# A change to a kernel

A Trainium2 kernel in raw Bass. Each change is traced through the code before it is run; then its result is given, and at the end why.

## The inputs

From the reference program:

~~~python
D_MODEL = 1024
BATCH = 1
SEQ = 512
DEPTH = 2
CHUNK = 64
N_A_LAYERS = DEPTH // 2
N_B_LAYERS = DEPTH - N_A_LAYERS
A_HEADS = 8
A_HEAD_K = 128
A_HEAD_V = 128
A_QK_WIDTH = A_HEADS * A_HEAD_K
A_V_WIDTH = A_HEADS * A_HEAD_V
A_CONV = 4
A_CONV_WIDTH = 2 * A_QK_WIDTH + A_V_WIDTH
A_IN_WIDTH = 2 * A_QK_WIDTH + 2 * A_V_WIDTH + 2 * A_HEADS
B_HEADS = 16
B_HEAD_DIM = 64
B_WIDTH = B_HEADS * B_HEAD_DIM
LEFT_CHUNKS = 8
BAND = (LEFT_CHUNKS + 1) * CHUNK
REL_CLIP = 256
FFN_DIM = 2816
FFN_CONV = 3
EPS = 1e-6
NEG_INF = -1e30
DEPTH_2 = 1
N_HEADS_SB = 8
HEAD_DIM_SB = 64
D_SB = N_HEADS_SB * HEAD_DIM_SB
N_GROUPS_SGU = 8
GROUP_DIM_SGU = 64
D_SGU = N_GROUPS_SGU * GROUP_DIM_SGU
SGU_CHUNK = 128
Q_BLOCK = 128
IN_WIDTHS = (D_SB, D_SB, D_SB, D_SB, D_SGU, D_SGU, D_SGU, D_MODEL, D_MODEL)
D_IN = 4 * D_SB + 3 * D_SGU + 2 * D_MODEL
_drawn_inputs = setup_inputs
def setup_inputs(seed=0):
    out = dict(first_inputs(seed))
    for name, value in second_inputs(seed + 1).items():
        if name != "x":
            out[name + "_2"] = value
    return out
def setup_inputs(seed=0):
    import zlib
    import numpy as np
    out = dict(_drawn_inputs(seed))
    spreads = {}
    factors = {'a_out_norm': 4.032,
     'kv_norm': 8.0,
     'b_norm': 8.0,
     'b_rel_bias': 5.647,
     'f_norm': 2.693,
     'f_conv_b': 5.509,
     'sgu_ln_g_2': 3.434,
     'sgu_ln_b_2': 3.077,
     'b_spatial_2': 2.938}
    for name, (base, spread) in spreads.items():
        noise = np.random.default_rng([zlib.crc32(name.encode()), seed]).standard_normal(out[name].shape)
        drawn = base * np.exp(spread * noise) if base else spread * noise
        out[name] = __import__('jax').numpy.asarray(drawn.astype(out[name].dtype))
    for name, factor in factors.items():
        out[name] = (out[name] * factor).astype(out[name].dtype)
    return out
~~~

## The kernel

This version passes the check below. Parts that the changes do not touch are left out, as marked.

~~~python
from contextlib import ExitStack
import concourse.bass as bass
from concourse import mybir
F32 = mybir.dt.float32
F32R = mybir.dt.float32r
ALU = mybir.AluOpType
ACT = mybir.ActivationFunctionType
AX_X = mybir.AxisListType.X
P = 128
S = 512
D = 1024
KD = D // P
NC = S // P
# ... lines 14 to 20 left out
EPS = 1e-6
# ... lines 22 to 28 left out
C_ID, C_ONE, C_CUM, C_SUF, C_M1, C_INCL2, C_NEGD, C_LEV = 0, 1, 2, 3, 4, 5, 7, 8
NCONST = C_LEV + len(LEVELS)
# ... lines 31 to 64 left out
        which = 0 if kc == 8 else 1
# ... lines 66 to 72 left out
def build(nc, xT, w8, w11, w_gates, consts, vecs, a_log, dt_bias, rel_flip, ln_gb, w_spat, b_spat, outT,
# ... lines 74 to 77 left out
    with ctx:
        top = [16512]
        LIMIT = 229344
        def sb(name, shape, dt=F32, at=None):
            size = 4
            for d in shape[1:]:
                size *= d
            size = (size + 31) // 32 * 32
            where = top[0] if at is None else at
            assert where + size <= LIMIT, (name, where + size - LIMIT)
            if at is None:
                top[0] = where + size
            return nc.alloc_sbuf_tensor_at(name, list(shape), dt, offset=where)
# ... lines 91 to 93 left out
            def sb(self, name, shape, dt=F32):
                size = 4
                for d in shape[1:]:
                    size *= d
                t = sb(name, shape, dt, at=self.at)
                self.at += (size + 31) // 32 * 32
                return t
        made = {}
        def ev(name):
            if name not in made:
                made[name] = ctx.enter_context(nc.semaphore(name))
            return made[name]
# ... lines 106 to 110 left out
        cst = sb("cst", [P, NCONST, P])
# ... lines 112 to 118 stand in the diff
        tmp_more = sb("tmp_more", [P, 2, S], at=LIMIT - 4 * S * 4)
# ... lines 120 to 129 left out
        o_hi = r.sb("o_hi", [P, HA, S], F32R)
# ... lines 131 to 137 stand in the diff
        crow = r.sb("crow", [P, S])
        brow = r.sb("brow", [P, S])
        ecrow = r.sb("ecrow", [P, S])
        dec = r.sb("dec", [P, NC, P])
        gates_at = r.at
        gd = r.sb("gd", [P, NC, 2, P])
# ... lines 144 to 149 stand in the diff
        vn = r.sb("vn", [P, NC, P])
# ... lines 151 to 165 left out
        sq_o = r.sb("sq_o", [P, S])
        ro = r.sb("ro", [P, S])
# ... lines 168 to 181 left out
        bias = r.sb("bias", [P, 2, S])
# ... lines 183 to 229 left out
        pa = ctx.enter_context(nc.psum_tensor("pa", [P, 2, S], F32))
        pb = ctx.enter_context(nc.psum_tensor("pb", [P, S], F32))
        pc = ctx.enter_context(nc.psum_tensor("pc", [P, S], F32))
        pd = ctx.enter_context(nc.psum_tensor("pd", [P, S], F32))
# ... lines 234 to 240 stand in the diff
        w_hi_ready, w_lo_ready = ev("w_hi_ready"), ev("w_lo_ready")
# ... lines 242 to 248 left out
        for name, after in zip(stages, stages[1:]):
            if st[name].slots == st[after].slots:
                st[name].follow = st[after]
        def normed(k):
            return tmp[:, k % 4, :] if k % 4 < 2 else tmp_more[:, k % 4 - 2, :]
        def bank(s, j):
            if s is st["stick_z"] and j >= 2:
                return [acc[:, 2, :], pa[:, 0, :]][j - 2]
# ... lines 257 to 259 left out
        def turned(ap, b):
# ... lines 261 to 266 stand in the diff
            if count > 1:
# ... lines 268 to 277 left out
        def _(sp):
# ... lines 279 to 284 left out
            for name in stages:
                s = st[name]
                if name == "delta":
# ... lines 288 to 294 left out
                    sp.dma_start(cst[:], consts).then_inc(ev("consts_landed"), 16)
# ... lines 296 to 356 left out
        def _(pool):
# ... lines 358 to 363 stand in the diff
            pool.dma_start(row_dram.rearrange("a r p -> r a p"), rows[:]).then_inc(ev("rows_stored"), 16)
# ... lines 365 to 372 left out
            pool.wait_ge(ev("bias_table"), 16)
# ... lines 374 to 380 stand in the diff
                pool.wait_ge(ev("ecrow_ready"), i)
                pool.wait_ge(ev("kb_ready"), i)
                load_rows(i)
            if "attn" in stages:
                pool.wait_ge(ev("bias_table"), 48)
                pool.wait_ge(acc_free, st["attn"].first)
                for n in range(2 * PAIRS):
# ... lines 388 to 391 left out
                    pool.dma_start(bias[:, n % 2, :], bias_dram[n, :, :]).then_inc(ev("bias_landed"), 16)
            if "stick" in stages:
                pool.wait_ge(acc_free, st["stick_z"].first)
                moved = ((slice(0, LAST), slice(0, LAST)), (slice(LAST, LAST + 1), slice(P - 1, P)), (slice(LAST + 1, P), slice(LAST, P - 1)))
                for to, of in moved:
                    pool.dma_start(order[to, 0:3, :], consts[of, C_SUF:C_NEGD + 1:2, :]).then_inc(ev("tables_landed"), 16)
# ... lines 398 to 405 left out
                for to, of in moved:
                    nc.gpsimd.tensor_copy(order[:, O_SUF, to], order[:, O_ROWS, of]).then_inc(ev("heads_zeroed"), 1)
# ... lines 408 to 426 left out
        def _(pe):
            mm = nc.tensor.matmul
            turn = nc.tensor.transpose
# ... lines 430 to 458 left out
            def strips(s, i, js, done, upto):
                while done < upto:
                    j, m0 = js[done // (3 * KD)], done % (3 * KD)
                    m1 = min(3 * KD, m0 + upto - done)
                    strip(s, i, j, m0, m1)
                    done += m1 - m0
            def norm(n):
                pe.wait_ge(ev("ssq_added"), KD * (n + 1))
                mm(pd[:], ones, ssq[:], start=True, stop=True).then_inc(ev("norm_sum"), 1)
# ... lines 468 to 471 left out
            pe.wait_ge(ev("zeroed"), 1)
# ... lines 473 to 475 left out
            for k in range(KD + 3):
                if k < KD:
# ... lines 478 to 482 left out
                    m = mm(acc[:, 2, :], wg_lo[:, k, :], xhi[:, k, :], start=False, stop=(k == KD - 1))
# ... lines 484 to 491 left out
            for t in range(NC):
                m = turn(pb[:, t * 16:(t + 1) * 16], sq[0:16, 0, t * P:t * P + P], cst[0:16, C_ID, 0:16])
# ... lines 494 to 497 left out
            mm(pb[:, 0:32], cst[:, C_CUM, :], gcols, start=True, stop=True)
            mm(pb[:, 32:64], ones, gcols, start=True, stop=True).then_inc(ev("gate_pe"), 1)
            tile(s, -1, 2, k0=6)
            pe.wait_ge(ev("gate_dve"), at(GATE_DVE, "cc_ready"))
            turn(pc[0:32, 0:P], cc[:].rearrange("p h t -> p (h t)"), ident)
# ... lines 503 to 513 stand in the diff
                    pe.wait_ge(acc_free, o.first)
                    pe.wait_ge(ready, count)
# ... lines 516 to 526 stand in the diff
                    m = turn(pb[:, t * P:t * P + P], kn[:, t * P:t * P + P], ident)
                m.then_inc(ev("k_turned"), 1)
            def turn_v(i):
                pe.wait_ge(ev("qkv_silu"), i * 3 + 3)
                for t in range(NC):
                    m = turn(pc[:, t * P:t * P + P], ys[:, 2, t * P:t * P + P], ident)
                m.then_inc(ev("v_turned"), 1)
            def gram(i):
                pe.wait_ge(ev("kb_ready"), i + 1)
                for t in range(NC):
# ... lines 537 to 548 stand in the diff
                done = 0
# ... lines 550 to 561 stand in the diff
                        strips(s, i, (2, 3), done, done + AFTER_X[n])
# ... lines 563 to 573 stand in the diff
                    else:
                        strips(s, i, (2, 3), done, done + AFTER_JOIN[n])
                        done += AFTER_JOIN[n]
            def delta(i, last, last_qkv=False):
                levels(i, last)
                done = [0]
                def fill(count):
                    if last:
                        upto = 10 + (done[0] + count) * 4 // (3 * KD)
                        out_pieces(st["a_out"], o_hi, o_lo, ev("o_lo_ready"), HA - 1, 10 + done[0] * 4 // (3 * KD), upto)
                    else:
                        strips(s, i + 1, (0, 1), done[0], done[0] + count)
                    done[0] += count
                if not last:
                    fill(BEFORE_STATE)
                pe.wait_ge(ev("tt_ready"), (i + 1) * (NL + 1))
                for t in range(NC):
                    q = slice(t * P, t * P + P)
                    if t > 0:
# ... lines 593 to 600 stand in the diff
                        mm(pc[:, q], tt[:, t, :], rr[:, t, :], start=True, stop=True).then_inc(ev("v_done"), 1)
# ... lines 602 to 608 stand in the diff
                    if t < NC - 1:
                        mm(pd[:, q], kend[:, t, :], vn[:, t, :], start=True, stop=True).then_inc(ev("s_done"), 1)
                    m = mm(acc[:, 2, q], vn[:, t, :], gd[:, t, 1, :], start=(t == 0), stop=True)
                    if t == NC - 1:
                        m.then_inc(ev("o_done"), 1)
                    if not last_qkv or done[0] + AFTER_S[t] <= 3 * KD:
                        fill(AFTER_S[t])
                if not last:
# ... lines 617 to 634 stand in the diff
            pe.wait_ge(ev("gate_act"), at(GATE_ACT, "ecl_ready"))
            turn_k(0)
# ... lines 637 to 645 stand in the diff
            delta(HA - 1, True)
# ... lines 647 to 681 left out
            def attention(n):
# ... lines 683 to 704 left out
                def fill(step, half):
                    done, upto = [min(whole, 3 * n + lead) for n in (step, step + 1)]
                    cut = min(whole, done + 2)
                    if done < whole:
                        dense(*((cut, upto) if half else (done, cut)))
                    elif half:
                        first = -(-(whole - lead) // 3)
                        next_dense(*((n - first) * 14 // (units + 3 - first) for n in (step, step + 1)))
# ... lines 713 to 717 left out
                def scores(u):
# ... lines 719 to 726 left out
                    mm(out, q, at_ks[:, e, 1, 0:(b + 1) * P], start=False, stop=True).then_inc(ev("scores_done"), 1)
# ... lines 728 to 848 left out
            def merge():
                s = st["merge"]
                def both_up(i, start=False):
# ... lines 852 to 859 left out
                    product(s, 2, pa[:, 0, :], yb_hi, yb_lo, 7 if start else 4, 8, x_at=-4, first=4).then_inc(acc_done, 1)
# ... lines 861 to 881 left out
            if "stick" in stages:
# ... lines 883 to 885 left out
                mm(pc[:], ones, ssq2, start=True, stop=True).then_inc(ev("norm2_sum"), 1)
# ... lines 887 to 909 left out
        def _(act):
# ... lines 911 to 928 left out
            def split_x(m, gain, hi, k):
                A(hi[:, k, :], h[:, k, :], ACT.Copy, scale=gain[:, k, :]).then_inc(ev("x_hi_ready"), 1)
# ... lines 931 to 939 left out
            def root(n):
                act.wait_ge(ev("norm_sum"), n + 1)
                A(rstd[:], pd[:], ACT.Ln, bias=eps_d, scale=1.0 / D).then_inc(ev("norm_ln"), 1)
                act.wait_ge(ev("norm_ln"), n + 1)
                A(rstd[:], rstd[:], ACT.Exp, scale=-0.5).then_inc(ev("rstd_ready"), 1)
            act.dma_start(wg[:], w_gates).then_inc(ev("wg_landed"), 16)
# ... lines 946 to 952 stand in the diff
            act.wait_ge(ev("gains_landed"), 16)
            for k in range(KD):
# ... lines 955 to 959 left out
                A(normed(k), h[:, k, :], ACT.Square).then_inc(ev("h_squared"), 1)
                if k == 0:
                    act.wait_ge(ev("wg_landed"), 16)
                    act.wait_ge(ev("zeroed"), 2)
# ... lines 964 to 972 left out
            def conv_newest(j, head, i):
                w = vec[:, V_ACONV + 32 * (j - 1):V_ACONV + 32 * j].rearrange("p (h t) -> p h t", t=4)
                act.wait_ge(acc_free, s.number(i, j) + 1)
# ... lines 976 to 987 stand in the diff
            act.wait_ge(ev("consts_landed"), 32)
            conv_newest(1, 0, -1)
            act.wait_ge(ev("gate_dve"), at(GATE_DVE, "gate_abs"))
            A(t1[:], t1[:], ACT.Exp, scale=-1.0).then_inc(ev("gate_act"), 1)
            act.wait_ge(ev("gate_act"), at(GATE_ACT, "gate_exp"))
            A(t1[:], t1[:], ACT.Ln, bias=1.0).then_inc(ev("gate_act"), 1)
            act.wait_ge(ev("gate_dve"), at(GATE_DVE, "kes_diff"))
            A(ecl[:].rearrange("p h t -> p (h t)"), pb[:, 32:64], ACT.Exp).then_inc(ev("gate_act"), 1)
# ... lines 996 to 998 left out
            silu(-1, 1)
# ... lines 1000 to 1011 stand in the diff
                act.wait_ge(ev("dec_exponent"), i + 1)
                A(dec[:], dec[:], ACT.Exp).then_inc(ev("dec_ready"), 1)
            def kend_of(i):
                act.wait_ge(ev("k_turned"), i + 1)
                for t in range(NC):
                    x = A(kend[:, t, :], pb[:, t * P:t * P + P], ACT.Copy, scale=kes[:, i, t:t + 1])
                x.then_inc(ev("kend_ready"), 1)
            def bv_of(i):
                act.wait_ge(ev("v_turned"), i + 1)
                for t in range(NC):
                    x = A(bv[:, t, :], pc[:, t * P:t * P + P], ACT.Copy, scale=beta[:, i, t:t + 1])
                x.then_inc(ev("bv_ready"), 1)
            def ecrow_of(i):
                act.wait_ge(ev("rows_landed"), i * 32 + 32)
                A(ecrow[:], crow[:], ACT.Exp).then_inc(ev("ecrow_ready"), 1)
            def delta(i, last, last_qkv=False):
# ... lines 1028 to 1036 left out
                A(ys[:, 3, :], ys[:, 3, :], ACT.Silu).then_inc(ev("z_silu"), 1)
                if not last:
# ... lines 1039 to 1045 stand in the diff
                        cast(s, i + 1, 1)
                def vn_of(t):
                    act.wait_ge(ev("v_done"), i * NC + (t + 1))
                    A(vn[:, t, :], pc[:, t * P:t * P + P], ACT.Copy).then_inc(ev("vn_ready"), 1)
# ... lines 1050 to 1054 left out
                if not last:
# ... lines 1056 to 1062 stand in the diff
                act.wait_ge(ev("o_done"), i + 1)
                A(sq_o[:], acc[:, 2, :], ACT.Square).then_inc(ev("o_squared"), 1)
                A(osb[:], acc[:, 2, :], ACT.Copy)
# ... lines 1066 to 1082 stand in the diff
            ecrow_of(0)
            tables("silu_and_others")
# ... lines 1085 to 1093 left out
            def residual(name, n, after=None, gain=None):
# ... lines 1095 to 1097 left out
                def body(i, last):
                    for j in range(s.n):
# ... lines 1100 to 1104 left out
                        if s.kc == KD or j % 2:
# ... lines 1106 to 1109 left out
                            A(tmp[:, m % 2, :], h[:, i * per + m, :], ACT.Square).then_inc(ev("h_squared"), 1)
# ... lines 1111 to 1120 left out
            def ffn(layer, n, after, gain):
# ... lines 1122 to 1125 left out
                def body(i, last):
                    for j in range(4):
# ... lines 1128 to 1132 left out
                        if g == 1:
                            act.wait_ge(ev("ffn_conv"), i * 4 + (2 * KF * layer + j))
                            A(fy[:, j - 1, :], fy[:, j - 1, :], ACT.Silu).then_inc(ev("gate_silu"), 1)
# ... lines 1136 to 1139 left out
            def attention():
# ... lines 1141 to 1148 left out
                def turned_v(i, e):
# ... lines 1150 to 1154 left out
                    A(at_vs[:, :, e, 0, :], chunks(acc[:, 2, :])[:, :, 64 * e:64 * e + 64], ACT.Copy).then_inc(ev("vt_hi_ready"), 1)
# ... lines 1156 to 1164 left out
                for step in range(units + 5):
                    i, r = step // 8, step % 8
                    if 7 <= step < units + 4 and step % 4 == 3:
# ... lines 1168 to 1172 left out
                        A(at_o[own, :], pd[64:P, :], ACT.Copy).then_inc(ev("at_o_steps"), 1)
# ... lines 1174 to 1178 left out
                    if 1 <= step < units + 1:
                        u, w = step - 1, ((step - 1) % 4 + 1) * P
                        act.wait_ge(ev("prob_rsum"), u + 1)
                        A(prob[:, u % 3, 0:w], prob[:, u % 3, 0:w], ACT.Copy, scale=psum_[:, u % 8:u % 8 + 1]).then_inc(ev("prob_ready"), 1)
                    if 2 <= step < units + 2:
# ... lines 1184 to 1187 left out
                        A(turned(pt_hi, b), chunks([pb, pc][u % 2][:])[:, 0:b + 1, :], ACT.Copy).then_inc(ev("pt_hi_ready"), 1)
# ... lines 1189 to 1209 left out
            def stick():
# ... lines 1211 to 1222 left out
                for step in range(units + 5):
                    i, v = step // 8, step % 8
                    if step < units:
# ... lines 1226 to 1228 left out
                        A(zs[:, e, g], pa[:, u % 2, 0:(4 - k) * P], ACT.Copy).then_inc(ev("zs_ready"), 1)
                    if 1 <= step < units + 1:
# ... lines 1231 to 1233 left out
                        A(sw[:, e, g], sw[:, e, g], ACT.Exp, scale=-1.0).then_inc(ev("z_exp"), 1)
                        act.wait_ge(ev("z_exp"), u + 1)
                        A(sw[:, e, g], sw[:, e, g], ACT.Ln, bias=1.0).then_inc(ev("z_ln"), 1)
# ... lines 1237 to 1249 left out
            def gating():
                s = st["sgu"]
                def body(i, last):
# ... lines 1253 to 1262 left out
                    A(gz[:], gz[:], ACT.Silu).then_inc(ev("gz_ready"), 1)
                    tables("natural_log_exp_and_others")
                    act.wait_ge(ev("var_ready"), i + 1)
                    A(var[:], var[:], ACT.Ln, bias=eps_d, scale=1.0 / 64).then_inc(ev("var_ln"), 1)
                    act.wait_ge(ev("var_ln"), i + 1)
                    A(var[:], var[:], ACT.Exp, scale=-0.5).then_inc(ev("rvar_ready"), 1)
# ... lines 1269 to 1309 left out
            if "stick" in stages:
                act.wait_ge(ev("norm_sum"), n + 1)
                A(rstd1, pd[:], ACT.Ln, bias=eps_d, scale=1.0 / D).then_inc(ev("norm_ln"), 1)
                act.wait_ge(ev("norm_ln"), n + 1)
                A(rstd[:], rstd1, ACT.Exp, scale=-1.0).then_inc(ev("norm2_act"), 1)
                act.wait_ge(ev("norm2_act"), at(NORM2_ACT, "rvar1_ready"))
                A(rstd1, rstd1, ACT.Exp, scale=-0.5).then_inc(ev("norm2_act"), 1)
                act.wait_ge(ev("var2_ready"), 1)
                A(rstd[:], rstd[:], ACT.Ln, bias=eps_d, scale=1.0 / D).then_inc(ev("norm2_act"), 1)
                act.wait_ge(ev("norm2_act"), at(NORM2_ACT, "norm2_ln"))
                A(rstd[:], rstd[:], ACT.Exp, scale=-0.5).then_inc(ev("norm2_act"), 1)
# ... lines 1321 to 1323 left out
                for j in range(4):
# ... lines 1325 to 1327 left out
                    A(sk_z[:, j, :], tmp[:, j % 2, :], ACT.Silu).then_inc(ev("sk_z_ready"), 1)
# ... lines 1329 to 1341 left out
        def _(dve):
            tt_ = nc.vector.tensor_tensor
            ts_ = nc.vector.tensor_scalar
            stt = nc.vector.scalar_tensor_tensor
# ... lines 1346 to 1348 left out
            def low_ahead(s, i, j, last):
                if j + s.slots < s.n:
                    low(s, i, j + s.slots)
                elif not last:
                    low(s, i + 1, j + s.slots - s.n)
                elif s.follow:
# ... lines 1355 to 1359 left out
            def split_x(m, gain, hi, lo, k):
                dve.wait_ge(ev("x_hi_ready"), k + (KD * m + 1))
                stt(lo[:, k, :], h[:, k, :], gain[:, k, :], hi[:, k, :].bitcast(F32), ALU.mult, ALU.subtract
                    ).then_inc(ev("x_lo_ready"), 1)
# ... lines 1364 to 1370 stand in the diff
            s = st["delta"]
            dve.wait_ge(ev("gains_landed"), 16)
            for k in range(KD):
                split_x(0, gains(G_A), xhi, xlo, k)
                if k == 0:
                    dve.wait_ge(ev("wg_hi_ready"), 1)
                    dve.wait_ge(ev("zeroed"), 3)
# ... lines 1378 to 1381 left out
                tt_(ssq[:], ssq[:], normed(k), ALU.add).then_inc(ev("ssq_added"), 1)
# ... lines 1383 to 1403 left out
            tt_(sq[0:16, 0, :], acc[0:16, 2, :], rstd[0:16, :], ALU.mult).then_inc(ev("gate_dve"), 1)
# ... lines 1405 to 1408 left out
            ts_(beta[:], t0[:], 1.0, None, ALU.add).then_inc(ev("gate_dve"), 1)
# ... lines 1410 to 1412 left out
            tt_(gg[:], gates[:, 8:16, :], dtb[:].unsqueeze(2).to_broadcast(hc), ALU.add).then_inc(ev("gate_dve"), 1)
            dve.wait_ge(ev("gate_dve"), at(GATE_DVE, "gate_sum"))
            stt(t1[:], gg[:], -1.0, gg[:], ALU.mult, ALU.max).then_inc(ev("gate_dve"), 1)
# ... lines 1416 to 1418 left out
            stt(gg[:], gg[:], 0.0, t1[:], ALU.max, ALU.add).then_inc(ev("gate_dve"), 1)
            dve.wait_ge(ev("gate_dve"), at(GATE_DVE, "gate_soft"))
            dve.wait_ge(ev("gate_act"), at(GATE_ACT, "alog_exp"))
            stt(gg[:], gg[:], -1.0, alog[:].unsqueeze(2).to_broadcast(hc), ALU.mult, ALU.mult).then_inc(ev("gate_dve"), 1)
# ... lines 1423 to 1425 left out
            nc.vector.tensor_copy(flat(cc), pb[:, 0:32]).then_inc(ev("gate_dve"), 1)
            dve.wait_ge(ev("gate_dve"), at(GATE_DVE, "cc_ready"))
            dve.wait_ge(ev("gate_dve"), at(GATE_DVE, "beta_ready"))
            tt_(flat(kes), pb[:, 32:64], flat(cc), ALU.subtract).then_inc(ev("gate_dve"), 1)
# ... lines 1430 to 1432 left out
            nc.vector.tensor_copy(rows[:].rearrange("r a p -> r (a p)"), pc[0:32, 0:2 * P]).then_inc(ev("gate_dve"), 1)
            dve.wait_ge(ev("gate_act"), at(GATE_ACT, "nbe_exp"))
            stt(nbe[:], nbe[:], -1.0, beta[:], ALU.mult, ALU.mult).then_inc(ev("gate_dve"), 1)
# ... lines 1436 to 1441 left out
            conv_older(-1, 3, 0)
# ... lines 1443 to 1451 stand in the diff
            def exponent(i):
                dve.wait_ge(ev("rows_landed"), i * 32 + 32)
                for t in range(NC):
                    x = ts_(dec[:, t, :], crow[:, t * P:t * P + P], cc[:, i, t:t + 1], 0.0, ALU.subtract, ALU.min)
                x.then_inc(ev("dec_exponent"), 1)
            def gram(i, after=None):
                dve.wait_ge(ev("dec_ready"), i + 1)
                if after is not None:
                    dve.wait_ge(ev("o_done"), after + 1)
# ... lines 1461 to 1480 stand in the diff
                        if gap in (0, 1):
# ... lines 1482 to 1495 left out
                    if gap == 10:
# ... lines 1497 to 1513 stand in the diff
                for t in range(NC):
                    q = slice(t * P, t * P + P)
                    if t > 0:
                        dve.wait_ge(ev("ks_done"), i * (NC - 1) + t)
                        stt(rr[:, t, :], pb[:, q], nbe[:, i, t:t + 1], bv[:, t, :], ALU.mult, ALU.add
# ... lines 1519 to 1522 left out
                        if t == 2 and not last and not last_qkv:
                            low(s, i + 1, 1)
                    if t < NC - 1:
                        dve.wait_ge(ev("s_done"), i * (NC - 1) + (t + 1))
                        if t == 0:
                            nc.vector.tensor_copy(state[:], pd[:, q]).then_inc(ev("state_ready"), 1)
                        else:
                            dve.wait_ge(ev("state_ready"), i * (NC - 1) + t)
                            stt(state[:], state[:], ecl[:, i, t:t + 1], pd[:, q], ALU.mult, ALU.add
                                ).then_inc(ev("state_ready"), 1)
                if not last:
                    unit_qk(i + 1)
# ... lines 1535 to 1547 stand in the diff
                dve.wait_ge(ev("o_hi_ready"), i + 1)
                tt_(o_lo[:, i, :], oy[:], o_hi[:, i, :].bitcast(F32), ALU.subtract).then_inc(ev("o_lo_ready"), 1)
            dve.wait_ge(ev("gate_dve"), at(GATE_DVE, "nbe_ready"))
            dve.wait_ge(ev("gate_act"), at(GATE_ACT, "ecl_ready"))
            unit_qk(0)
            exponent(0)
# ... lines 1554 to 1560 stand in the diff
            delta(HA - 2, False, True)
            delta(HA - 1, True)
            def residual(name, n, m_x=None, gain=None):
# ... lines 1564 to 1569 left out
                def body(i, last):
                    for j in range(s.n):
                        m = j if s.kc == KD else j // 2
                        if s.kc == KD or j % 2:
                            dve.wait_ge(acc_done, s.number(i, j) + 1)
                            tt_(h[:, i * per + m, :], h[:, i * per + m, :], acc[:, m % 2, :], ALU.add
# ... lines 1576 to 1581 left out
                        if s.kc == KD or j % 2:
# ... lines 1583 to 1586 left out
                            tt_(ssq[:], ssq[:], tmp[:, m % 2, :], ALU.add).then_inc(ev("ssq_added"), 1)
                            if twice:
                                dve.wait_ge(ev("hg_squared"), i * per + (m + 1))
                                tt_(ssq2, ssq2, tmp_more[:, 0, :], ALU.add).then_inc(ev("ssq2_added"), 1)
# ... lines 1591 to 1618 left out
            def attention(n):
                s = st["attn"]
                units = 8 * PAIRS
                def take(i, j):
                    dve.wait_ge(acc_done, s.number(i, j) + 1)
                    if j == 1:
                        stt(at_q, acc[:, 1, :], 0.125, rstd[:], ALU.mult, ALU.mult).then_inc(acc_free, 1)
# ... lines 1626 to 1650 left out
                for step in range(units + 5):
                    i, r = step // 8, step % 8
                    if step < units:
# ... lines 1654 to 1659 left out
                        nc.vector.tensor_tensor_reduce(prob[:, u % 3, 0:w], pa[:, u % 2, 0:w], bias[:, e, S - w:S], -1.0, TOP,
                                                       ALU.add, ALU.min, nmax[:, u % 8:u % 8 + 1]).then_inc(ev("biased"), 1)
# ... lines 1662 to 1670 left out
                    if 7 <= step < units + 4 and step % 4 == 3:
# ... lines 1672 to 1674 left out
                        tt_(at_o[own, :], pd[0:64, :], at_o[own, :], ALU.add).then_inc(ev("at_o_steps"), 1)
# ... lines 1676 to 1699 left out
            def stick():
# ... lines 1701 to 1720 left out
                for step in range(units + 5):
# ... lines 1722 to 1725 left out
                    if step < units:
# ... lines 1727 to 1729 left out
                        stt(sw[:, e, g], zs[:, e, g], -1.0, zs[:, e, g], ALU.mult, ALU.max).then_inc(ev("z_abs"), 1)
# ... lines 1731 to 1739 left out
                    if 1 <= step < units + 1:
# ... lines 1741 to 1743 left out
                        stt(sp[:, e, g], zs[:, e, g], 0.0, sw[:, e, g], ALU.max, ALU.add).then_inc(ev("sp_whole"), 1)
# ... lines 1745 to 1757 left out
                    if step >= 11 and v == 3:
                        n = step // 8 - 1
                        dve.wait_ge(ev("sk_o_done"), n + 1)
                        tt_(sk_o[:], pd[:], sk_z[:, n, :], ALU.mult).then_inc(ev("sk_o_ready"), 1)
# ... lines 1762 to 1765 left out
            def gating():
                s = st["sgu"]
                def body(i, last):
# ... lines 1769 to 1776 left out
                    nc.vector.tensor_reduce(mu[:], turned, AX_X, ALU.add).then_inc(ev("vnorm_step"), 1)
                    dve.wait_ge(ev("vnorm_step"), i * 6 + 1)
                    ts_(mu[:], mu[:], 1.0 / 64, None, ALU.mult).then_inc(ev("vnorm_step"), 1)
# ... lines 1780 to 1958 left out
~~~

## The check

Each version is built for the chip and then run in the instruction-level simulator with its race detector on. The run must end, and the outputs must be finite and agree with the reference within bounds. A version can fail by a data race, a semaphore race, a deadlock, NaN or inf, wrong values, a read of memory that it has not written, or a refusal by the build. The simulator fills memory that was never written with NaN and refuses most reads of bytes that still belong to an earlier tile. The race detector takes semaphore waits and drains, with what follows from them, as order. Queue order serves between TensorE's matmuls and transposes, except in the row-tile case below; on another engine it does not order a compute instruction's write after an earlier compute instruction's read, whatever the distance. It also counts as data races, when nothing orders them, two engines on one PSUM bank and 32-partition quadrant, reads included; two matmuls from different row tiles of one tiling mode into one bank and quadrant; and two Pool instructions in which different Q7 cores both read or both write the same 16 partitions, the cores being counted from each operand's start partition. A wait on an engine's compute instruction covers its earlier compute instructions. Most reads of SBUF or PSUM bytes last written under another tensor's name are refused, padding included.

## Change 1, to the kernel above

~~~diff
--- before.py
+++ after.py
@@ -112,7 +112,7 @@
         vec = sb("vec", [P, NVEC])
         ssq = sb("ssq", [P, S])
         rstd = sb("rstd", [P, S])
-        epst = sb("epst", [P, 1])
+        epst = sb("epst", [P, 2])
         begun = sb("begun", [P, 16])
         gain2 = sb("gain2", [P, KD])
         tmp = sb("tmp", [P, 2, S])
@@ -131,7 +131,8 @@
         o_lo = r.sb("o_lo", [P, HA, S], F32R)
         ys = r.sb("ys", [P, 4, S])
         sq = r.sb("sq", [P, 2, S])
-        rqk = r.sb("rqk", [P, 2, S])
+        rqk = r.sb("rqk", [P, S])
+        r.at += 3 * P * 4
         kq = r.sb("kq", [P, NC, 2, P])
         kn = r.sb("kn", [P, S])
         qe = r.sb("qe", [P, S])
@@ -144,6 +145,7 @@
         tn = r.sb("tn", [P, NC, P])
         tt = r.sb("tt", [P, NC, P])
         xm = r.sb("xm", [P, NC, P])
+        xm32 = r.sb("xm32", [P, NC, 32])
         kend = r.sb("kend", [P, NC, P])
         bv = r.sb("bv", [P, NC, P])
         rr = r.sb("rr", [P, NC, P])
@@ -234,7 +236,7 @@
         ext_dram = nc.dram_tensor("ext_dram", [2 * PAIRS, EXT], F32, kind="Internal").ap()
         bias_dram = nc.dram_tensor("bias_dram", [2 * PAIRS, P, S], F32, kind="Internal").ap()
         row_dram = nc.dram_tensor("row_dram", [2, HA * NC, P], F32, kind="Internal").ap()
-        eps_d = epst[:, 0:1]
+        eps_d, eps_q = epst[:, 0:1], epst[:, 1:2]
         ident = cst[:, C_ID, :]
         ones = cst[:, C_ONE, :]
         raw_landed = [ev(f"raw_landed{j}") for j in range(4)]
@@ -261,6 +263,8 @@
             return ap[:, b:4 * b + 1:3, :]
         def chunks(ap):
             return ap.rearrange("p (t q) -> p t q", t=NC)
+        def even_blocks(ap):
+            return ap.rearrange("p (g a c) -> p g a c", g=2, a=2)[:, :, 0, :]
         def over_chunks(ap):
             return ap.unsqueeze(1).to_broadcast([P, NC, P])
         def each(eng, count, body):
@@ -358,6 +362,7 @@
             nc.gpsimd.memset(rr[:], 0.0).then_inc(ev("zeroed"), 1)
             nc.gpsimd.memset(wg_hi[:].bitcast(F32), 0.0).then_inc(ev("zeroed"), 1)
             nc.gpsimd.memset(wg_lo[:].bitcast(F32), 0.0).then_inc(ev("zeroed"), 1)
+            nc.gpsimd.memset(xm32[:], 0.0).then_inc(ev("zeroed"), 1)
             pool.dma_start(relf[:], rel_flip).then_inc(ev("tables_landed"), 16)
             nc.gpsimd.memset(negs[:], NEG).then_inc(ev("zeroed"), 1)
             pool.wait_ge(ev("gate_dve"), at(GATE_DVE, "rows_ready"))
@@ -374,7 +379,7 @@
             pool.dma_start(bias_dram, bass.AP(ext_dram.tensor, P - 1, [[EXT, 2 * PAIRS], [-1, P], [1, S]])
                            ).then_inc(ev("bias_table"), 16)
             pool.wait_ge(ev("bias_table"), 32)
-            pool.wait_ge(ev("zeroed"), 4)
+            pool.wait_ge(ev("zeroed"), 5)
             pool.dma_start(bias_dram[:, 0:64, S - 64:S].rearrange("h p x -> p h x"),
                            negs[:].unsqueeze(1).to_broadcast([64, 2 * PAIRS, 64])).then_inc(ev("bias_table"), 16)
             with pool.Fori(1, HA) as i:
@@ -503,11 +508,11 @@
             turn(pc[0:32, P:2 * P], beta[:].rearrange("p h t -> p (h t)"), ident).then_inc(ev("gate_pe"), 1)
             tile(s, -1, 3)
             NL = len(LEVELS)
-            AFTER_X, AFTER_JOIN = [5, 5, 4, 4, 4, 4], [5, 5, 4, 4, 4, 0]
+            AFTER_X, AFTER_JOIN = [5, 5, 5, 5, 3, 3], [5, 5, 4, 4, 3, 1]
             OUT_X, OUT_JOIN = [(0, 0), (1, 2), (3, 4), (5, 6), (7, 8), (9, 10)], [(0, 1), (2, 3), (4, 5), (6, 7), (8, 9), (10, 10)]
             BEFORE_STATE = 4
             AFTER_V, AFTER_S, AFTER_KS = [3, 0, 3, 3], [3, 3, 3, 0], [0, 0, 3, 3]
-            AFTER_GRAM = 10
+            AFTER_GRAM = 20
             assert sum(AFTER_X) + sum(AFTER_JOIN) == 2 * 3 * KD
             def out_pieces(o, hi, lo, ready, count, done, upto):
                 if done == 0:
@@ -516,11 +521,9 @@
                 for c in range(done, upto):
                     j, k = c // (KD - 1), c % (KD - 1)
                     tile(o, 0, j, hi, lo, k0=k, k1=k + 1)
-            def sums_of(i, half):
-                pe.wait_ge(ev("qk_squared"), i + 1)
-                m = mm(pa[:, half, :], ones, sq[:, half, :], start=True, stop=True)
-                if half == 1:
-                    m.then_inc(ev("qk_sums"), 1)
+            def sums_of_k(i):
+                pe.wait_ge(ev("k_squared"), i + 1)
+                mm(pa[:, 1, :], ones, sq[:, 1, :], start=True, stop=True).then_inc(ev("k_sums"), 1)
             def turn_k(i):
                 pe.wait_ge(ev("kn_ready"), i + 1)
                 for t in range(NC):
@@ -537,12 +540,6 @@
                     m = mm(pa[:, t // 2, (t % 2) * 2 * P:(t % 2 + 1) * 2 * P], kn[:, t * P:t * P + P],
                            kq[:, t, :, :].rearrange("p a q -> p (a q)"), start=True, stop=True)
                 m.then_inc(ev("gram_done"), 1)
-            def first_turn(i):
-                pe.wait_ge(ev("tt_ready"), i * (NL + 1) + 1)
-                pe.wait_ge(ev("o_ln"), i + 1)
-                for t in range(NC):
-                    m = turn(pd[:, t * P:t * P + P], tt[:, t, :], ident)
-                m.then_inc(ev("tn_turned"), 1)
             def levels(i, last):
                 pe.wait_ge(ev("kend_ready"), i + 1)
                 pe.wait_ge(ev("bv_ready"), i + 1)
@@ -550,12 +547,13 @@
                 for n in range(NL):
                     pe.wait_ge(ev("tn_ready"), i * NL + (n + 1))
                     for t in range(NC):
-                        m = mm(pb[:, t * P:t * P + P], gd[:, t, 0, :], tn[:, t, :], start=True, stop=True)
+                        if n < NL - 2:
+                            m = mm(pb[:, t * P:t * P + P], gd[:, t, 0, :], tn[:, t, :], start=True, stop=True)
+                        elif n == NL - 2:
+                            m = mm(pb[0:96, t * 64:t * 64 + 64], gd[:, t, 0, 32:P], even_blocks(tn[:, t, :]), start=True, stop=True)
+                        else:
+                            m = mm(pb[0:64, t * 64:t * 64 + 64], gd[:, t, 0, 64:P], tn[:, t, 0:64], start=True, stop=True)
                     m.then_inc(ev("x_done"), 1)
-                    if n > 0:
-                        for t in range(NC):
-                            m = turn(pd[:, t * P:t * P + P], tn[:, t, :], ident)
-                        m.then_inc(ev("tn_turned"), 1)
                     if last:
                         out_pieces(st["a_out"], o_hi, o_lo, ev("o_lo_ready"), HA - 1, *OUT_X[n])
                     else:
@@ -563,11 +561,15 @@
                         done += AFTER_X[n]
                     pe.wait_ge(ev("xm_ready"), i * NL + (n + 1))
                     pe.wait_ge(ev("tt_ready"), i * (NL + 1) + (n + 1))
+                    if n == NL - 1:
+                        pe.wait_ge(ev("o_ln"), i + 1)
                     for t in range(NC):
-                        if n < NL - 1:
+                        if n < NL - 2:
                             m = mm(pc[:, t * P:t * P + P], tt[:, t, :], xm[:, t, :], start=True, stop=True)
+                        elif n == NL - 2:
+                            m = mm(pc[0:96, t * 32:t * 32 + 32], tt[:, t, 32:P], xm32[:, t, :], start=True, stop=True)
                         else:
-                            m = mm(pd[:, t * P:t * P + P], xm[:, t, :], tt[:, t, :], start=True, stop=True)
+                            m = mm(pd[0:64, t * 64:t * 64 + 64], xm[:, t, 0:64], tt[:, t, 64:P], start=True, stop=True)
                     m.then_inc(ev("join_done"), 1)
                     if last:
                         out_pieces(st["a_out"], o_hi, o_lo, ev("o_lo_ready"), HA - 1, *OUT_JOIN[n])
@@ -593,8 +595,6 @@
                         pe.wait_ge(ev("state_ready"), i * (NC - 1) + t)
                         mm(pb[:, q], kn[:, q], state[:], start=True, stop=True).then_inc(ev("ks_done"), 1)
                         mm(acc[:, 2, q], state[:], qe[:, q], start=True, stop=False)
-                        if t == 1 and not last:
-                            sums_of(i + 1, 0)
                         if not last_qkv or done[0] + AFTER_KS[t] <= 3 * KD:
                             fill(AFTER_KS[t])
                         pe.wait_ge(ev("r_ready"), i * (NC - 1) + t)
@@ -602,7 +602,7 @@
                     else:
                         mm(pc[:, q], tt[:, t, :], bv[:, t, :], start=True, stop=True).then_inc(ev("v_done"), 1)
                     if t == 1 and not last:
-                        sums_of(i + 1, 1)
+                        sums_of_k(i + 1)
                     if not last_qkv or done[0] + AFTER_V[t] <= 3 * KD:
                         fill(AFTER_V[t])
                     pe.wait_ge(ev("vn_ready"), i * NC + (t + 1))
@@ -617,18 +617,15 @@
                     turn_k(i + 1)
                     turn_v(i + 1)
                     gram(i + 1)
-                pe.wait_ge(ev("o_squared"), i + 1)
+                pe.wait_ge(ev("o_with_q"), i + 1)
                 mm(pd[:], ones, sq_o[:], start=True, stop=True).then_inc(ev("o_sums"), 1)
                 if not last:
                     if not last_qkv:
                         fill(AFTER_GRAM)
+                        fill(2 * 3 * KD - done[0])
                     elif done[0] < 3 * KD:
                         fill(3 * KD - done[0])
-                    first_turn(i + 1)
-                    if not last_qkv:
-                        fill(2 * 3 * KD - done[0])
-            sums_of(0, 0)
-            sums_of(0, 1)
+            sums_of_k(0)
             strips(s, 0, (0, 1), 0, 3 * KD)
             pe.wait_ge(ev("gate_dve"), at(GATE_DVE, "rows_ready"))
             pe.wait_ge(ev("gate_dve"), at(GATE_DVE, "kes_diff"))
@@ -637,9 +634,8 @@
             gram(0)
             strips(s, 0, (0, 1), 3 * KD, 3 * KD + 6)
             turn_v(0)
-            strips(s, 0, (0, 1), 3 * KD + 6, 2 * 3 * KD - 10)
-            first_turn(0)
-            strips(s, 0, (0, 1), 2 * 3 * KD - 10, 2 * 3 * KD)
+            strips(s, 0, (0, 1), 3 * KD + 6, 2 * 3 * KD)
+            pe.wait_ge(ev("zeroed"), 4)
             with pe.Fori(0, HA - 2) as i:
                 delta(i, False)
             delta(HA - 2, False, True)
@@ -946,7 +942,7 @@
             act.dma_start(alog[:], a_log.partition_broadcast(P)).then_inc(ev("gates_landed"), 16)
             act.dma_start(dtb[:], dt_bias.partition_broadcast(P)).then_inc(ev("gates_landed"), 16)
             tables("natural_log_exp_and_others")
-            act.wait_ge(ev("eps_ready"), 1)
+            act.wait_ge(ev("eps_ready"), 2)
             for n, name in enumerate(FROM_ONE_ACT):
                 A(begun[:, 8 + n:9 + n], eps_d, ACT.Copy).then_inc(ev(name), 1)
             s = st["delta"]
@@ -976,12 +972,20 @@
                 A(ys[:, j - 1, :], tmp[:, j % 2, :], ACT.Copy, scale=w[:, head, 3:4]).then_inc(ev("conv_newest"), 1)
             def silu(i, j):
                 act.wait_ge(ev("conv_done"), i * 3 + (3 + j))
-                A(ys[:, j - 1, :], ys[:, j - 1, :], ACT.Silu).then_inc(ev("qkv_silu"), 1)
-            def square_qk(i):
-                act.wait_ge(ev("qkv_silu"), i * 3 + 4)
-                A(sq[:, 0, :], ys[:, 0, :], ACT.Square)
+                if j == 1 and not (isinstance(i, int) and i < 0):
+                    act.wait_ge(ev("gram_done"), i + 1)
+                    act.wait_ge(ev("qe_ready"), i + 1)
+                    act.wait_ge(ev("q_squared"), i + 1)
+                A(kq[:, :, 1, :] if j == 1 else ys[:, j - 1, :], chunks(ys[:, 0, :]) if j == 1 else ys[:, j - 1, :], ACT.Silu
+                  ).then_inc(ev("qkv_silu"), 1)
+            def square_k(i):
                 act.wait_ge(ev("qkv_silu"), i * 3 + 5)
-                A(sq[:, 1, :], ys[:, 1, :], ACT.Square).then_inc(ev("qk_squared"), 1)
+                A(sq[:, 1, :], ys[:, 1, :], ACT.Square).then_inc(ev("k_squared"), 1)
+            def square_q(i):
+                act.wait_ge(ev("qkv_silu"), i * 3 + 1)
+                if not (isinstance(i, int) and i == 0):
+                    act.wait_ge(ev("o_with_q"), i)
+                A(chunks(sq[:, 0, :]), kq[:, :, 1, :], ACT.Square, scale=EPS ** 0.5 * P).then_inc(ev("q_squared"), 1)
             act.wait_ge(ev("gate_pe"), at(GATE_PE, "gates_turned"))
             gates = pb[:, 0:64].rearrange("p (t c) -> p c t", c=16)
             A(t0[:], gates[:, 0:8, :], ACT.Exp, scale=-1.0).then_inc(ev("gate_act"), 1)
@@ -1000,12 +1004,13 @@
             conv_newest(2, 0, -1)
             cast(s, 0, 0)
             silu(-1, 2)
-            square_qk(-1)
+            square_q(0)
+            square_k(-1)
             tables("natural_log_exp_and_others")
             conv_newest(3, 0, -1)
-            def qk_norms(i):
-                act.wait_ge(ev("qk_sums"), i + 1)
-                A(rqk[:], pa[:], ACT.Ln, bias=eps_d).then_inc(ev("rqk_ln"), 1)
+            def k_norms(i):
+                act.wait_ge(ev("k_sums"), i + 1)
+                A(rqk[:], pa[:, 1, :], ACT.Ln, bias=eps_d).then_inc(ev("rqk_ln"), 1)
                 act.wait_ge(ev("rqk_ln"), i + 1)
                 A(rqk[:], rqk[:], ACT.Exp, scale=-0.5).then_inc(ev("rqk_ready"), 1)
             def decay(i):
@@ -1039,7 +1044,7 @@
                     conv_newest(2, i + 1, i)
                     cast_ahead(s, i, 2, False)
                     silu(i, 2)
-                    square_qk(i)
+                    square_k(i)
                     conv_newest(3, i + 1, i)
                     if not last_qkv:
                         act.wait_ge(acc_done, s.number(i, 3) + 1)
@@ -1056,7 +1061,7 @@
                     decay(i + 1)
                 vn_of(2)
                 if not last:
-                    qk_norms(i + 1)
+                    k_norms(i + 1)
                 vn_of(3)
                 if not last and not last_qkv:
                     cast_ahead(s, i + 1, 0, False)
@@ -1066,17 +1071,18 @@
                 if not last:
                     kend_of(i + 1)
                 act.wait_ge(ev("o_sums"), i + 1)
-                A(ro[:], pd[:], ACT.Ln, bias=eps_d, scale=1.0 / P).then_inc(ev("o_ln"), 1)
+                A(ro[:], pd[:], ACT.Ln, bias=eps_q, scale=1.0 / P).then_inc(ev("o_ln"), 1)
                 act.wait_ge(ev("o_ln"), i + 2)
                 A(ro[:], ro[:], ACT.Exp, scale=-0.5).then_inc(ev("ro_ready"), 1)
                 if not last:
                     bv_of(i + 1)
                     ecrow_of(i + 1)
+                    square_q(i + 1)
                 act.wait_ge(ev("oy_ready"), i + 1)
                 A(o_hi[:, i, :], oy[:], ACT.Copy).then_inc(ev("o_hi_ready"), 1)
             act.wait_ge(ev("gate_act"), at(GATE_ACT, "kes_ready"))
             act.wait_ge(ev("gate_dve"), at(GATE_DVE, "beta_ready"))
-            qk_norms(0)
+            k_norms(0)
             act.wait_ge(acc_done, 3)
             cast(s, 0, 1)
             decay(0)
@@ -1364,7 +1370,8 @@
             def clear_ssq(n, out=None):
                 nc.vector.memset(ssq[:] if out is None else out, 0.0).then_inc(ev("ssq_cleared"), 1)
                 dve.wait_ge(ev("ssq_cleared"), n + 1)
-            nc.vector.memset(epst[:], EPS).then_inc(ev("eps_ready"), 1)
+            nc.vector.memset(epst[:, 1:2], EPS * EPS * P).then_inc(ev("eps_ready"), 1)
+            nc.vector.memset(epst[:, 0:1], EPS).then_inc(ev("eps_ready"), 1)
             for n, name in enumerate(FROM_ONE_DVE):
                 nc.vector.memset(begun[:, n:n + 1], 0.0).then_inc(ev(name), 1)
             clear_ssq(0)
@@ -1443,9 +1450,7 @@
             NL = len(LEVELS)
             def unit_qk(i):
                 dve.wait_ge(ev("rqk_ready"), i + 1)
-                tt_(kn[:], ys[:, 1, :], rqk[:, 1, :], ALU.mult).then_inc(ev("kn_ready"), 1)
-                stt(kq[:, :, 1, :], chunks(ys[:, 0, :]), float(P) ** -0.5, chunks(rqk[:, 0, :]), ALU.mult, ALU.mult
-                    ).then_inc(ev("qn_ready"), 1)
+                tt_(kn[:], ys[:, 1, :], rqk[:], ALU.mult).then_inc(ev("kn_ready"), 1)
                 dve.wait_ge(ev("kn_ready"), i + 1)
                 dve.wait_ge(ev("rows_landed"), i * 32 + 32)
                 tt_(kq[:, :, 0, :], chunks(kn[:]), chunks(brow[:]), ALU.mult).then_inc(ev("kb_ready"), 1)
@@ -1461,20 +1466,28 @@
                 tt_(gd[:], dec[:].unsqueeze(2).to_broadcast([P, NC, 2, P]),
                     cst[:, C_INCL2:C_INCL2 + 2, :].unsqueeze(1).to_broadcast([P, NC, 2, P]), ALU.mult
                     ).then_inc(ev("decay_masked"), 1)
+                if after is not None:
+                    with_q(after)
                 dve.wait_ge(ev("decay_masked"), i + 1)
                 dve.wait_ge(ev("gram_done"), i + 1)
                 tt_(gd[:].rearrange("p t a q -> p (t a q)"), pa[:].rearrange("p a q -> p (a q)"),
                     gd[:].rearrange("p t a q -> p (t a q)"), ALU.mult).then_inc(ev("gd_ready"), 1)
-                dve.wait_ge(ev("gd_ready"), i + 1)
-                tt_(tt[:], gd[:, :, 0, :], over_chunks(cst[:, C_M1, :]), ALU.mult).then_inc(ev("m1_ready"), 1)
-                dve.wait_ge(ev("m1_ready"), i + 1)
+                dve.wait_ge(ev("gd_ready"), i * 2 + 1)
+                tt_(tt[:], gd[:, :, 0, :], over_chunks(cst[:, C_M1, :]), ALU.mult).then_inc(ev("gd_ready"), 1)
+                dve.wait_ge(ev("gd_ready"), i * 2 + 2)
                 tt_(tt[:], tt[:], over_chunks(ident), ALU.add).then_inc(ev("tt_ready"), 1)
-            def first_tn(i):
-                dve.wait_ge(ev("tn_turned"), i * NL + 1)
-                nc.vector.tensor_copy(tn[:], chunks(pd[:])).then_inc(ev("tn_ready"), 1)
-                dve.wait_ge(ev("qn_ready"), i + 1)
+                dve.wait_ge(ev("tt_ready"), i * (NL + 1) + 1)
+                turn_blocks(tn, tt).then_inc(ev("tn_ready"), 1)
+            def turn_blocks(out, of):
+                return nc.vector.transpose(out[:].rearrange("p t q -> p (t q)"), of[:].rearrange("p t q -> p (t q)"))
+            def with_q(i):
+                dve.wait_ge(ev("o_squared"), i + 1)
+                dve.wait_ge(ev("q_squared"), i + 1)
+                tt_(sq_o[:], sq_o[:], sq[:, 0, :], ALU.add).then_inc(ev("o_with_q"), 1)
+            def decayed_q(i):
+                dve.wait_ge(ev("qkv_silu"), i * 3 + 1)
                 dve.wait_ge(ev("ecrow_ready"), i + 1)
-                tt_(chunks(qe[:]), kq[:, :, 1, :], chunks(ecrow[:]), ALU.mult)
+                tt_(chunks(qe[:]), kq[:, :, 1, :], chunks(ecrow[:]), ALU.mult).then_inc(ev("qe_ready"), 1)
             def delta(i, last, last_qkv=False):
                 def between(gap):
                     if last:
@@ -1497,17 +1510,29 @@
                         take(i, 3)
                 for n in range(NL):
                     dve.wait_ge(ev("x_done"), i * NL + (n + 1))
-                    tt_(xm[:], chunks(pb[:]), over_chunks(cst[:, C_LEV + n, :]), ALU.mult).then_inc(ev("xm_ready"), 1)
-                    if n > 0:
-                        dve.wait_ge(ev("tn_turned"), i * NL + (n + 1))
-                        nc.vector.tensor_copy(tt[:], chunks(pd[:])).then_inc(ev("tt_ready"), 1)
+                    if n < NL - 2:
+                        tt_(xm[:], chunks(pb[:]), over_chunks(cst[:, C_LEV + n, :]), ALU.mult).then_inc(ev("xm_ready"), 1)
+                    elif n == NL - 2:
+                        x = pb[0:96, 0:4 * 64].rearrange("p (t c) -> p t c", t=NC)
+                        ts_(xm32[32:64], x[0:32, :, 0:32], -1.0, None, ALU.mult)
+                        ts_(xm32[96:P], x[64:96, :, 32:64], -1.0, None, ALU.mult).then_inc(ev("xm_ready"), 1)
+                    else:
+                        x = pb[0:64, 0:4 * 64].rearrange("p (t c) -> p t c", t=NC)
+                        ts_(xm[64:P, :, 0:64], x, -1.0, None, ALU.mult).then_inc(ev("xm_ready"), 1)
                     between(2 * n)
                     dve.wait_ge(ev("join_done"), i * NL + (n + 1))
-                    if n < NL - 1:
+                    if n < NL - 2:
                         tt_(tn[:], tn[:], chunks(pc[:]), ALU.add).then_inc(ev("tn_ready"), 1)
+                        dve.wait_ge(ev("tn_ready"), i * NL + (n + 2))
+                        turn_blocks(tt, tn).then_inc(ev("tt_ready"), 1)
+                    elif n == NL - 2:
+                        x = pc[0:96, 0:4 * 32].rearrange("p (t c) -> p t c", t=NC)
+                        nc.vector.tensor_copy(tn[32:64, :, 0:32], x[0:32]).then_inc(ev("tn_ready"), 1)
+                        nc.vector.transpose(tt[0:32, :, 32:64], x[0:32])
+                        nc.vector.transpose(tt[64:96, :, 96:P], x[64:96]).then_inc(ev("tt_ready"), 1)
                     else:
-                        dve.wait_ge(ev("tt_ready"), i * (NL + 1) + (n + 1))
-                        tt_(tt[:], tt[:], chunks(pd[:]), ALU.add).then_inc(ev("tt_ready"), 1)
+                        x = pd[0:64, 0:4 * 64].rearrange("p (t c) -> p t c", t=NC)
+                        nc.vector.tensor_copy(tt[0:64, :, 64:P], x).then_inc(ev("tt_ready"), 1)
                     between(2 * n + 1)
                 if not last:
                     conv_older(i, 3, i + 1, (1, 2))
@@ -1535,13 +1560,15 @@
                     if not last_qkv:
                         low(s, i + 1, 2)
                     gram(i + 1, i)
+                else:
+                    with_q(i)
                 dve.wait_ge(ev("ro_ready"), i + 1)
                 stt(oy[:], osb[:], vec[:, V_AOUT:V_AOUT + 1], ro[:], ALU.mult, ALU.mult).then_inc(ev("on_ready"), 1)
                 dve.wait_ge(ev("on_ready"), i + 1)
                 dve.wait_ge(ev("z_silu"), i + 1)
                 tt_(oy[:], oy[:], ys[:, 3, :], ALU.mult).then_inc(ev("oy_ready"), 1)
                 if not last:
-                    first_tn(i + 1)
+                    decayed_q(i + 1)
                     dve.wait_ge(ev("oy_ready"), i + 1)
                     take(i + 1, 0)
                 dve.wait_ge(ev("bias_table"), 48)
@@ -1554,7 +1581,7 @@
             low(s, 0, 1)
             take(0, 0)
             gram(0)
-            first_tn(0)
+            decayed_q(0)
             low(s, 0, 2)
             with dve.Fori(0, HA - 2) as i:
                 delta(i, False)
~~~

### Trace

1. The hunks, in order.
- `epst` becomes `[P, 2]`.
- `rqk` becomes `[P, S]`, with `r.at += 3 * P * 4` after it. `xm32` `[P, NC, 32]` is new, after `xm`.
- `eps_q` and `even_blocks` are new.
- Pool gets a fourth `zeroed` increment for `xm32`, so its own wait goes 4 to 5.
- PE: new fill counts; `sums_of` becomes `sums_of_k` (bank `pa[:, 1]`); `first_turn` and the `tn_turned` transposes go. Levels 4 and 5 use smaller matmuls in `pb`, `pc`, `pd`. `o_with_q` replaces `o_squared`.
- ACT: the q silu writes `kq[:, :, 1, :]`; `square_k`, `square_q` and `k_norms` are new; `ro` uses `eps_q`.
- DVE: two `epst` memsets, no `qn_ready`, `gd_ready` counts two per head, and `turn_blocks`, `with_q`, `decayed_q` and new level bodies appear.

2. Space. `rqk` took 4096 bytes; now 2048 + 1536 = 3584. `xm32` takes 4·32·4 = 512. So `kq` through `xm` move down 512 bytes, and `kend` onward stays put. `epst` stays inside its 32-byte slot. Could the early gate tensors placed at `gates_at` cover `xm32`, which Pool zeroes at the start? From `gates_at`, `gd` 4096 + `tn`, `tt`, `xm` at 2048 each gives 10240 bytes before `xm32`. The gate tensors' sizes are left out, so nothing printed shows an overlap.

3. The q algebra. Old q was q·P^-0.5·(Σq²+e)^-0.5. With raw q, the output o' is larger by P^0.5·(Σq²+e)^0.5. The old norm of o then equals o'·(Σo'²/P + e·P·Σq² + e²·P)^-0.5. `square_q` stores (e^0.5·P·q)² = e·P²·q²; the ones matmul and `scale=1.0 / P` give e·P·Σq². `EPS * EPS * P` is the remaining term. Values agree.

4. Counts around q.
- `silu(-1, 1)` makes `qkv_silu` 1, and `square_q(0)` waits for 1. For head i+1 it waits 3(i+1)+1, the first silu of that head.
- `silu(i, 1)` overwrites `kq[:, :, 1]` after `gram_done`, `qe_ready` and `q_squared` reach i+1, which covers the PE, DVE and ACT readers.
- Those come from the prologue or from `delta(i-1)`, so there is no cycle. With i = 6 (an int not below 0) the waits are emitted too.
- Is `ys[:, 0]` rewritten by the next `conv_newest` with the silu read unordered on ACT? `act.wait_ge(ev("qkv_silu"), i * 3 + 1)` in `square_q` closes it.
- PE `gram` waits only `kb_ready`. That follows DVE's `rqk_ready` wait, and the ACT increment there covers the silu before it.

5. `sq_o`. ACT writes it, and DVE adds `sq[:, 0]` after `o_squared` and `q_squared`. PE sums it after `o_with_q`. `square_q(i+1)` waits `o_with_q` ≥ i+1 before it overwrites `sq[:, 0]`. ACT waits `o_sums` before the next head, covering PE's read. Cycle? PE issues `gram(i + 1)` before it waits for `o_with_q`, and `with_q` stands before DVE's wait on `gram_done`. ACT squares o before `kend_of(i + 1)`. Each side can advance. The last head takes `else: with_q(i)`, and `q_squared` has then reached 8.

6. Prologue and constants. `eps_ready` is waited at 2 by ACT after both memsets. `xm32` is `zeroed` number 4; PE waits 4 before the loop, and DVE's first `xm32` write follows an `x_done` from PE. `negs` is number 5, which Pool awaits.

7. Levels 0 to 3. The blocks grow from 2 to 32, so `tt` and `tn` are block diagonal in 32×32 blocks. The Trainium skill's Vector engine page says DVE transposes each 32×32 block independently; here that equals the full transpose. `tn_ready` is i·6+1 after `gram`; at level n DVE makes n+2, waits for it, and turns into `tt`. PE's join n has ended by `join_done`, so overwriting `tt` is safe. The DVE read of `tn` is ordered before its next write because PE's next join waits `tt_ready` and DVE waits that join.

8. Level 4.
- `gd[:, t, 0, 32:P]` gives rows 32..127 on partitions 0..95, and `even_blocks` takes columns 0:32 and 64:96, 64 in all.
- `x[0:32, :, 0:32]` is block (32:64, 0:32) and goes to `xm32[32:64]`. `x[64:96, :, 32:64]` is block (96:128, 64:96) and goes to `xm32[96:P]`. The other rows stay at the memset zero.
- The join with `tt[:, t, 32:P]` puts the new blocks at partitions 0:32 and 64:96. Their transposes go to `tt[0:32, :, 32:64]` and `tt[64:96, :, 96:P]`, which are the right places.
- `tn[96:P, :, 64:96]` is not updated. Is it read? Level 5 reads only `tn[:, t, 0:64]`, so no.
- Starts are multiples of 32, and each DVE instruction has one tensor input, so the two-input hang does not arise.
- The transposes take a PSUM input with a three-dimensional pattern; the Trainium skill does not say how such a pattern is cut. Each run is exactly 32 elements, so a flattened reading gives the intended blocks.

9. Level 5. `xm[64:P, :, 0:64]` is fresh, but rows 0:64 still hold level-3 values. Do they leak into the join? They multiply `tt[0:64, t, 64:P]`, which is zero: `turn_blocks` wrote all of `tt` at level 3 from block-diagonal `tn`, and level 4 wrote elsewhere. The finite leftovers add nothing. The product is the upper right 64×64 block, copied into `tt[0:64, :, 64:P]`.

10. Banks at these levels. DVE still reads `pc` after it raises `tn_ready` at level 4; of `pb`, `pc` and `pd`, PE then writes only `pb`, and its level-5 join goes to `pd`. `pc` is written again after the final `tt_ready`. `pd` is guarded by `o_ln` ≥ i+1, a count that the silent first increment makes mean head i-1. Every matmul here has `start=True` and no group is open in those banks. `tt_ready` totals 1+4+1+1 = 7 = NL+1, and `tn_ready` 1+4+1 = 6 = NL.

11. `pa[:, 1]` and `gd_ready`. `sums_of_k(i + 1)` follows PE's `tt_ready` wait, so DVE has read `pa`. ACT reads it before `rqk_ready`, and `gram(i + 1)` follows that. `gd_ready` is awaited at 2i+1 and 2i+2, one engine in order.

12. Fill counts. AFTER_X sums to 26 and AFTER_JOIN to 22, total 48. The state part is 4+9+9+6 = 28, plus 20 is 48. Strip j=3 now starts in the X fill of level 2 (25 > 24), one step earlier, before join 2. Does it need something DVE does only after `join_done` 2? The gap actions in `between` and the slot numbers are left out; no printed line shows such a cycle.

13. Weighing: no fault is established. The riskiest new access is the level-5 read of stale `xm` rows, closed by the zero block that `turn_blocks(tt, tn)` leaves in `tt`. The residual doubts are the strided PSUM transposes, the hidden overlap at `gates_at`, and the earlier j=3 strip. The forecast is a pass.

Verdict before the run: it passes the check (chance of passing: 77 in 100).

### Result

The version passed the check. It also gave the right result on a Trainium2 chip.

## Why change 1 passed

A near version failed with a data race:

~~~text
RaceCondition: Single-core race (core 0)
READ(epst_56) without proper synchronization with prior op WRITE(epst_56) which is DVE instruction #2, but this READ is only synchronized with DVE instructions through #1.
Prior Instruction I-7864 : DVE Memset out=[dt.float32@epst_56_set:[[2, 128], [1, 1]]] mode=Const constant=897988541  update:S[eps_ready]++1
Current Instruction I-5611 : ACT Activation wait:S[eps_ready]>=1 out=[dt.float32@begun_57_set+8:[[16, 128], [1, 1]]] in=[dt.float32@epst_56_set:[[2, 128], [1, 1]], 0, 1, 0] func=ActivationFunctionType.Copy  update:S[mg_hi_ready]++1
~~~

From that version to this one:

~~~diff
--- before.py
+++ after.py
@@ -943,5 +943,5 @@
             act.dma_start(dtb[:], dt_bias.partition_broadcast(P)).then_inc(ev("gates_landed"), 16)
             tables("natural_log_exp_and_others")
-            act.wait_ge(ev("eps_ready"), 1)
+            act.wait_ge(ev("eps_ready"), 2)
             for n, name in enumerate(FROM_ONE_ACT):
                 A(begun[:, 8 + n:9 + n], eps_d, ACT.Copy).then_inc(ev(name), 1)
~~~

The near version shows the thinnest margin. `epst` now has two columns, filled by two DVE memsets: `EPS * EPS * P` into `epst[:, 1:2]`, then `EPS` into `epst[:, 0:1]`. Each increments `eps_ready`. The near version waited for 1, so ACT's first Copy, which reads `eps_d`, was ordered after the first memset only. The message says just that: the read is "only synchronized with DVE instructions through #1" while the write is #2, whose constant 897988541 is the bit pattern of 1e-6. Before the change one memset filled `epst` and `eps_ready` ≥ 1 covered it. `act.wait_ge(ev("eps_ready"), 2)` now covers both columns for every later ACT read, `eps_q` included. The rule comes from the code's counts and the message: a wait covers only the increment it reaches and what precedes it.

The rest holds by dataflow. Raw q is compensated by the added eps·P·Σq² and by `eps_q`. The last 32×32 level leaves `tt` block diagonal, so stale `xm` rows 0:64 meet zeros in `tt[0:64, t, 64:P]`. `silu` overwrites `kq[:, :, 1, :]` only after `gram_done`, `qe_ready` and `q_squared`. The passing version also gave the right result on a chip; the near version on a chip: not run.

The trace in hindsight. The forecast was right. Step 6 covers the near version's fault: ACT waits `eps_ready` at 2 after both memsets, although step 13 ranked the stale `xm` rows as riskier. Steps 3, 4, 5 and 7 to 10 carry the pass. Recounted: 26 + 22 = 48 and 28 + 20 = 48 fills, seven `tt_ready` and six `tn_ready` per head, and the j=3 strip begun at 25 > 24. Step 2 (gate tensors at `gates_at`) and step 12 (`between`, slot numbers) rested on left-out lines, and step 8 left open the three-dimensional transpose from PSUM. The simulator pass and the chip run settle all three for this kernel at this shape.

To carry over. When one initialising write is split into several compute instructions of one engine that each increment the same semaphore, raise every consumer's wait to the count of the last write it reads, and check the issue order of the writes against the column read first.
